# A change to a kernel

A Trainium2 kernel in raw Bass. Each change is traced through the code before it is run; then its result is given, and at the end why.

## The inputs

From the reference program:

~~~python
D_MODEL = 1024
BATCH = 1
SEQ = 128
DEPTH = 2
DEC_BATCH = 1
DEC_SEQ = 1024
PAST_LEN = 256
GRID_W = 64
N_EVEN = (DEPTH + 1) // 2
N_ODD = DEPTH // 2
MOD_CHUNKS = 6
EPS = 1e-6
CONV_DIM = D_MODEL // 2
CONV_W = 3
N_Q_HEADS = 8
N_KV_HEADS = 2
GQA_GROUP = N_Q_HEADS // N_KV_HEADS
HEAD_DIM = (D_MODEL // 2) // N_Q_HEADS
WINDOW = 128
ATTN_BLOCK = 128
ROPE_BASE = 10000.0
AB_IN = 3 * CONV_DIM + (N_Q_HEADS + 2 * N_KV_HEADS) * HEAD_DIM
AB_OUT = CONV_DIM + N_Q_HEADS * HEAD_DIM
GLA_HEADS = 4
GLA_DK = (D_MODEL // 2) // GLA_HEADS
GLA_DV = D_MODEL // GLA_HEADS
GLA_RANK = 16
GLA_GATE_NORM = 16.0
GLA_CHUNK = 64
GLA_IN = 2 * GLA_HEADS * GLA_DK + 2 * GLA_HEADS * GLA_DV + 2 * GLA_RANK
D_FF = 4 * D_MODEL
NEG_INF = -1e30
kernel_name = 'hybrid_diffusion_conv_swa_gla_step'
_drawn_inputs = setup_inputs
def setup_inputs(seed: int = 0) -> dict:
    key = jax.random.key(seed)
    ks = jax.random.split(key, 24)
    f32 = jnp.float32
    def nrm(k, shape, s):
        return jax.random.normal(k, shape, f32) * s
    return {
        'x_prompt': nrm(ks[0], (BATCH, SEQ, D_MODEL), 1.0),
        'x_sample': nrm(ks[1], (DEC_BATCH, DEC_SEQ, D_MODEL), 1.0),
        'cache_k': nrm(ks[2], (DEC_BATCH, N_EVEN, PAST_LEN, N_KV_HEADS, HEAD_DIM), 1.0),
        'cache_v': nrm(ks[3], (DEC_BATCH, N_EVEN, PAST_LEN, N_KV_HEADS, HEAD_DIM), 1.0),
        'state_fwd': nrm(ks[4], (DEC_BATCH, N_ODD, GLA_HEADS, GLA_DK, GLA_DV), 0.5),
        'state_bwd': nrm(ks[5], (DEC_BATCH, N_ODD, GLA_HEADS, GLA_DK, GLA_DV), 0.5),
        'c': nrm(ks[6], (DEC_BATCH, D_MODEL), 1.0),
        'c_ctx': nrm(ks[7], (D_MODEL,), 1.0),
        'mod_w': nrm(ks[8], (DEPTH, D_MODEL, MOD_CHUNKS * D_MODEL), D_MODEL ** -0.5),
        'mod_b': nrm(ks[9], (DEPTH, MOD_CHUNKS * D_MODEL), 0.02),
        'norm_g': 1.0 + nrm(ks[10], (DEPTH, 4, D_MODEL), 0.05),
        'ab_w_in': nrm(ks[11], (N_EVEN, D_MODEL, AB_IN), D_MODEL ** -0.5),
        'conv_w': nrm(ks[12], (N_EVEN, CONV_W, CONV_DIM), CONV_W ** -0.5),
        'attn_sink': nrm(ks[13], (N_EVEN, N_Q_HEADS), 1.0),
        'ab_w_out': nrm(ks[14], (N_EVEN, AB_OUT, D_MODEL), AB_OUT ** -0.5),
        'gla_w_in': nrm(ks[15], (N_ODD, D_MODEL, GLA_IN), D_MODEL ** -0.5),
        'gla_gate_w': nrm(ks[16], (N_ODD, 2, GLA_RANK, GLA_HEADS * GLA_DK), GLA_RANK ** -0.5),
        'gla_gate_b': nrm(ks[17], (N_ODD, 2, GLA_HEADS * GLA_DK), 0.1),
        'gla_norm_g': 1.0 + nrm(ks[18], (N_ODD, GLA_DV), 0.05),
        'gla_w_out': nrm(ks[19], (N_ODD, GLA_HEADS * GLA_DV, D_MODEL), (GLA_HEADS * GLA_DV) ** -0.5),
        'mlp_w1': nrm(ks[20], (DEPTH, D_MODEL, D_FF), D_MODEL ** -0.5),
        'mlp_w2': nrm(ks[21], (DEPTH, D_FF, D_MODEL), D_FF ** -0.5),
    }
def setup_inputs(seed=0):
    import zlib
    import numpy as np
    out = dict(_drawn_inputs(seed))
    spreads = {}
    factors = {'cache_k': 3.552,
     'cache_v': 3.131,
     'state_fwd': 25.86,
     'state_bwd': 29.274,
     'attn_sink': 8.0,
     'gla_norm_g': 8.595}
    for name, (base, spread) in spreads.items():
        noise = np.random.default_rng([zlib.crc32(name.encode()), seed]).standard_normal(out[name].shape)
        drawn = base * np.exp(spread * noise) if base else spread * noise
        out[name] = __import__('jax').numpy.asarray(drawn.astype(out[name].dtype))
    for name, factor in factors.items():
        out[name] = (out[name] * factor).astype(out[name].dtype)
    return out
~~~

## The kernel

This version passes the check below. Parts that the changes do not touch are left out, as marked.

~~~python
from contextlib import ExitStack, contextmanager
import numpy as np
import concourse.bass as bass
from concourse import mybir
ALU = mybir.AluOpType
ACT = mybir.ActivationFunctionType
F32 = mybir.dt.float32
F32R = mybir.dt.float32r
U8 = mybir.dt.uint8
AX_X = mybir.AxisListType.X
P = 128
D = 1024
DC = D // P
TILES = 9
TOK = TILES * P
GROUPS = 3
GT = TILES // GROUPS
GN = GT * P
# ... lines 19 to 28 left out
GH = 4
# ... lines 30 to 33 left out
LEVELS = [64, 32, 16, 8, 4, 2, 1]
SLOTS = 4
# ... lines 36 to 42 left out
    def last(self, sem, lag=0):
        v = self.n.get(sem.name, 0) - lag
        if self.i is not None and self.per.get(sem.name, 0):
            v = self.i * self.per[sem.name] + v
        return v
# ... lines 48 to 50 left out
    add = next
# ... lines 52 to 54 left out
        before = dict(self.n)
# ... lines 56 to 63 left out
def build(nc, io):
    base = 16512
    Q = TILES * D * 4
    RA, RB, RC, RD = (base + i * Q for i in range(4))
    RW = base + 4 * Q
    PANEL = D * 4
    RS = RW + 3 * SLOTS * PANEL
    RK = RS + 9248
    def at(name, shape, dt, offset):
        return nc.alloc_sbuf_tensor_at(name, shape, dt, offset=offset)
# ... lines 74 to 113 left out
    gk = at("gk", [P, TILES, GH, P], F32, RD + Q // 2)
    gv = at("gv", [P, TILES, D], F32, RB)
    bc_f = at("bc_f", [P, TILES, GH, P], F32, RA)
    bc_b = at("bc_b", [P, TILES, GH, P], F32, RC)
# ... lines 118 to 125 left out
    TAIL = 2 * HG
# ... lines 127 to 134 left out
    gate1 = [at("gate10", [P, 2, D], F32, RA + TAIL), at("gate11", [P, 2, D], F32, RC)]
# ... lines 136 to 142 left out
    xn = at("xn", [P, GT, D], F32, RW + 8 * PANEL)
    t_g = at("t_g", [P, D], F32, RW + 11 * PANEL)
    raw = at("raw", [P, SLOTS, DC, P], F32, RW)
    w_hi = at("w_hi", [P, SLOTS, DC, P], F32R, RW + SLOTS * PANEL)
    w_lo = at("w_lo", [P, SLOTS, DC, P], F32R, RW + 2 * SLOTS * PANEL)
    w = RW
# ... lines 149 to 165 stand in the diff
    tot_b = at("tot_b", [P, TILES, GH], F32, RS + 8704)
    dec = at("dec", [P, 2 * TILES, GH], F32, RS + 8864)
    rs4 = at("rs4", [P, TILES, 2, GH], F32, RK + 6304)
# ... lines 169 to 186 left out
    with ExitStack() as ctx:
        ps = ctx.enter_context(nc.psum_tensor("ps", [P, 8, 512], F32))
        psf = ps[:, :, :].rearrange("p b n -> p (b n)")
        def sem(name):
            return ctx.enter_context(nc.semaphore(name))
# ... lines 192 to 211 left out
        act_own = sem("act_own")
# ... lines 213 to 229 left out
        pan_used = sem("pan_used")
# ... lines 231 to 270 left out
        gla_in = sem("gla_in")
# ... lines 272 to 274 left out
        g_ln = sem("g_ln")
        g_neg = sem("g_neg")
        g_sum = sem("g_sum")
        d_ready = sem("d_ready")
        e_ready = sem("e_ready")
        xt_ready = sem("xt_ready")
        gram_ready = sem("gram_ready")
        gram_taken = sem("gram_taken")
# ... lines 283 to 288 left out
        st_ready = sem("st_ready")
# ... lines 290 to 295 left out
        ot_ready = sem("ot_ready")
        gm_hi = sem("gm_hi")
        gm_lo = sem("gm_lo")
        dec_ready = sem("dec_ready")
        gla_free = sem("gla_free")
# ... lines 301 to 303 left out
        def attention_steps():
            out = []
            for b in range(TILES):
                if b == 0:
                    tiles = [("own", 0)]
                else:
                    tiles = [("ctx", 0), ("ctx", 1)] + [("own", t) for t in (b - 1, b, b + 1) if 1 <= t < TILES]
                out += [(b, j, u, tiles) for j in range(4) for u in range(2)]
            return out
        def s_bank(step):
            return psf[:, (3 + 2 * (step % 2)) * 512:(5 + 2 * (step % 2)) * 512]
        O_BANK, MOD_BANK = 2, 7
        LATE = 2 * KINDS * DC - 2 * DC
        def half_panel(w, k):
# ... lines 318 to 323 stand in the diff
        def flat(w):
            return w[:, :, :].rearrange("p c n -> p (c n)")
# ... lines 326 to 328 left out
        def _(sp):
            T = Tally()
            def small(dst, src):
                sp.dma_start(dst, src).then_inc(const_in, 16)
# ... lines 333 to 345 left out
            with T.loop(sp, 2, [(acc_free[b], 1) for b in range(4)]) as i:
                for b in range(4):
                    sp.wait_ge(acc_free[b], T.next(acc_free[b]))
                    sp.sem_inc(sp_gate, 1)
                    sp.dma_start(mod_w[b][:], rows[i, b]).then_inc(mod_landed[b], 16)
            def panel(slot, pieces):
                sp.wait_ge(panel_split, T.next(panel_split))
                sp.sem_inc(sp_gate, 1)
                for dst, src in pieces:
                    sp.dma_start(dst, src).then_inc(raw_landed[slot], 16)
# ... lines 356 to 371 left out
            def feed(pieces):
                s = fed[0] % SLOTS
                fed[0] += 1
                sp.wait_ge(pan_used, T.next(pan_used))
                sp.sem_inc(sp_gate, 1)
                for lo, up, c0, c1, src in pieces:
                    dst = p_raw[s][lo:up, c0:c1] if c1 == DC else p_raw[s][lo:up, :, 0:2 * RANK]
                    sp.dma_start(dst, src).then_inc(pan_in[s], 16)
            def out_rows(layer, c):
                if layer:
                    src = io["gla_w_out"][0][P * c:P * (c + 1), :]
                elif c < CC:
                    src = io["ab_w_out"][0][P * c:P * (c + 1), :]
                else:
                    for u in range(2):
                        r = CONV + 4 * HD * u + HD * (c - CC)
                        yield HD * u, HD * (u + 1), 0, DC, io["ab_w_out"][0][r:r + HD, :].rearrange("p (c n) -> p c n", n=P)
                    return
                yield 0, P, 0, DC, src.rearrange("p (c n) -> p c n", n=P)
# ... lines 391 to 405 left out
            def load_x(layer, n):
                if layer == 0:
                    if n == 0:
                        sp.dma_start(xt[0][:, 0, :], io["x_prompt"][0]).then_inc(x_loaded[0], 16)
                        sp.dma_start(xt[0][:, 1:3, :], io["x_sample"][0, 0:2 * P].rearrange("(t p) d -> p t d", p=P)).then_inc(
# ... lines 411 to 414 left out
                else:
                    sp.dma_start(xt[1][:, 3 * n:3 * n + 3, :], x_d[3 * n:3 * n + 3].rearrange("t p d -> p t d")).then_inc(
                        x_loaded[n], 16)
            def out_panels(layer, first):
                for p in range(first, OP_PANELS):
                    feed(out_rows(layer, p % DC))
                    if p in (3, 5, 7):
                        load_x(layer, (p - 3) // 2)
# ... lines 423 to 443 left out
            feed([(0, P, 0, 1, gla[:, GLA_IN - 2 * RANK:].rearrange("(k p) n -> p k n", p=P))])
            for f in range(8):
                feed([(0, P, 0, DC, columns(gla[:, 0:3 * D], f))])
            for g in range(GROUPS):
                for part in range(1, 3):
# ... lines 449 to 455 stand in the diff
                sp.dma_start(io["y_sample"][0, P * (t - 1):P * t], xt[1][:, t, :]).then_inc(y_last, 16)
            sp.wait_ge(y_last, 48)
        TURNS = [0] + list(range(TILES - 1, 0, -1))
        NL = len(LEVELS)
# ... lines 460 to 468 left out
                        out.append(("S", tile, level))
# ... lines 470 to 476 left out
        FACTORS = len(factor_at)
# ... lines 478 to 493 left out
        def factor(m):
            return ps[:, E_BANK[m % 2], :].rearrange("p (h n) -> p h n", h=GH)
# ... lines 496 to 502 stand in the diff
            gaps = gap_order()
            for r, (kind, tile, level) in enumerate(gaps):
# ... lines 505 to 507 left out
                if kind in ("k0", "q1"):
                    b = bc_b if kind == "q1" else bc_f
                    ref = tot_b[:, tile].unsqueeze(2) if kind == "q1" else b[:, tile, :, P - 1:P]
                    nc.gpsimd.tensor_tensor(out[:], b[:, tile], ref.broadcast_to([P, GH, P]), ALU.subtract).then_inc(d_ready, 1)
                    continue
                n = LEVELS[level]
                if n == 1:
                    f, b, x = halves(bc_f[:, tile], level), halves(bc_b[:, tile], level), halves(out[:], level)
                    nc.gpsimd.tensor_tensor(x[:, :, 0, :], b[:, :, 0, :], b[:, :, 1, :], ALU.subtract)
                    nc.gpsimd.tensor_tensor(x[:, :, 1, :], f[:, :, 1, :], f[:, :, 0, :], ALU.subtract).then_inc(d_ready, 1)
# ... lines 518 to 520 left out
                nc.gpsimd.tensor_tensor(out[:, :, :].rearrange("p h (b m) -> p (h b) m", m=2 * n), v, ref.broadcast_to(v.shape),
                                        ALU.subtract).then_inc(d_ready, 1)
        @block.gpsimd
        def _(pool):
# ... lines 525 to 527 left out
            pool.sem_inc(panel_split, 3)
            def split(slot, pieces=1, width=P):
                pool.wait_ge(raw_landed[slot], T.next(raw_landed[slot], 16 * pieces))
                pool.wait_ge(panel_used, T.next(panel_used))
                nc.gpsimd.tensor_tensor(w_hi[:, slot, :, 0:width], raw[:, slot, :, 0:width],
                                        one1[:].unsqueeze(1).broadcast_to([P, DC, width]), ALU.mult).then_inc(hi_split, 1)
                pool.wait_ge(hi_split, T.next(hi_split))
                nc.gpsimd.tensor_tensor(w_lo[:, slot, :, 0:width], raw[:, slot, :, 0:width],
                                        w_hi[:, slot, :, 0:width].bitcast(F32), ALU.subtract).then_inc(panel_split, 1)
# ... lines 537 to 568 left out
        def _(act):
# ... lines 570 to 579 left out
            def own(ins):
                ins.then_inc(act_own, 1)
                act.wait_ge(act_own, T.next(act_own))
# ... lines 583 to 664 left out
            for it in range(len(steps) + 4):
                if 3 <= it < len(steps) + 3:
                    b, j, u, tiles = steps[it - 3]
# ... lines 668 to 673 left out
                if it >= 4 and steps[it - 4][2] == 1:
                    b, j, u, tiles = steps[it - 4]
# ... lines 676 to 679 left out
                if it < len(steps):
                    b, j, u, tiles = steps[it]
# ... lines 682 to 694 left out
            def panel_hi(pieces=1, width=P):
                s = split[0] % SLOTS
                split[0] += 1
                act.wait_ge(pan_in[s], T.next(pan_in[s], 16 * pieces))
                nc.scalar.activation(p_hi[s][:, :, 0:width], p_raw[s][:, :, 0:width], ACT.Copy).then_inc(pan_hi, 1)
# ... lines 700 to 714 left out
            def turn_take(bank, g, layer, kind, c):
# ... lines 716 to 720 left out
                for lo, up, cond in conds(g):
                    last = nc.scalar.activation(h32[n % 2][:, lo * P:up * P], ps[:, bank, lo * P:up * P], ACT.Identity,
# ... lines 723 to 725 left out
            def gate_take(dst, bank, q):
                act.wait_ge(gate_done, T.next(gate_done))
# ... lines 728 to 742 stand in the diff
                        turn_take(c % 2, 0, layer, 3, c)
                    if p + 2 < OP_PANELS:
                        panel_hi(wide[(p + 2) % DC])
                    else:
                        panel_hi()
            def up_take(layer, i):
# ... lines 749 to 751 left out
                nc.scalar.activation(relu[b][:], ps[:, b, 0:GN], ACT.Relu).then_inc(up_read[b], 1)
# ... lines 753 to 829 left out
            act.wait_ge(hid_lo, GROUPS * NF)
# ... lines 831 to 853 left out
            def og_take(g):
                for t in range(GT):
# ... lines 856 to 858 left out
                    if i >= 2:
                        act.wait_ge(og_out[i % 2], 16 * (i // 2))
# ... lines 861 to 877 stand in the diff
            act.wait_ge(dve_set, 4)
            for d in range(2):
                act.dma_start(gw[d][RANK * d:RANK * (d + 1), :], io["gla_gate_w"][0, d]).then_inc(gla_in, 16)
            for q in range(2 * OP_PANELS):
                if q and q % DC == 0:
# ... lines 883 to 893 stand in the diff
            act.dma_start(st[1][:], io["state_bwd"][0, 0].rearrange("h k v -> k h v")).then_inc(st_in, 16)
            nc.scalar.activation(dec[:, 0:TILES, :], bc_f[:, :, :, P - 1], ACT.Exp, scale=1 / GATE_NORM)
            nc.scalar.activation(dec[:, TILES:2 * TILES, :], tot_b[:], ACT.Exp, scale=1 / GATE_NORM).then_inc(dec_ready, 1)
            for i in range(2):
                act.wait_ge(og_out[i], 16 * ((TILES + 1 - i) // 2))
            def exp_factor(kind, tile, level=0):
                m = factor_at[(kind, tile, level)]
                if m >= 2:
                    act.wait_ge(xt_ready, m - 1)
                s = 1 / GATE_NORM
                out = factor(m)
                if kind in ("k1", "q0"):
                    nc.scalar.activation(out, (bc_b if kind == "k1" else bc_f)[:, tile], ACT.Exp, scale=s).then_inc(e_ready, 1)
                elif kind in ("q1", "k0"):
                    r = gap_at[(kind, tile, 0)]
                    act.wait_ge(d_ready, r + 1)
                    nc.scalar.activation(out, dd[r % 4][:], ACT.Exp, scale=-s).then_inc(e_ready, 1)
# ... lines 911 to 920 left out
            def turn_take_k(bank):
                n = turns[0]
                turns[0] += 1
                act.wait_ge(khn_t, n + 1)
                if n >= 2:
                    act.wait_ge(upd_ready, n - 1)
                nc.scalar.activation(khn[n % 2][:].rearrange("p h n -> p (h n)"), ps[:, bank, :], ACT.Copy).then_inc(khn_ready, 1)
            def o_take(a):
                act.wait_ge(ob_ready, a + 1)
                nc.scalar.activation(o_b[TURNS[a]][:], psf[:, 3 * 512:5 * 512], ACT.Copy).then_inc(ob_taken, 1)
            for a, tile in enumerate(TURNS):
                if tile != 1:
                    exp_factor("k1", tile)
                for level in range(NL):
                    if LEVELS[level] > 1:
                        exp_factor("S", tile, level)
                    if level == 0:
                        if a >= 2:
                            act.wait_ge(ob_ready, a - 1)
# ... lines 940 to 953 stand in the diff
                if tile:
                    exp_factor("q1", tile)
# ... lines 956 to 961 stand in the diff
            def head_norm(tile):
                if tile:
                    act.wait_ge(o_sum, tile)
                for h in range(GH):
                    last = nc.scalar.activation(junk_n[:, h * DV:(h + 1) * DV], o_b[tile][:, h * DV:(h + 1) * DV], ACT.Square,
                                                accum_out=rs4[:, tile, 0, h:h + 1])
                own(last)
                nc.scalar.activation(rs4[:, tile, 1, :], rs4[:, tile, 0, :], ACT.Sqrt, bias=eps[:, 0:1],
                                     scale=1.0 / DV).then_inc(o_sq, 1)
            def gated_hi(tile):
                act.wait_ge(ot_ready, tile + 1)
                for s in range(2):
                    last = nc.scalar.activation(by_parity(m_hi[tile], s), turned_o(s), ACT.Copy, scale=vec2[:, 72 + s:73 + s])
# ... lines 975 to 986 stand in the diff
                        load_og(tile + 1)
# ... lines 988 to 993 stand in the diff
            act.sem_inc(gla_free, 1)
            out_stage(1)
            mlp(1)
            for t in range(GT):
# ... lines 998 to 1001 left out
        def _(dve):
            T = Tally()
            V = nc.vector
            def own(ins):
                ins.then_inc(dve_own, 1)
                dve.wait_ge(dve_own, T.next(dve_own))
# ... lines 1008 to 1010 left out
            for b in range(4):
                dve.sem_inc(acc_free[b], 1)
                T.add(acc_free[b])
            dve.sem_inc(sq_ready, 2)
            T.add(sq_ready, 2)
            dve.sem_inc(conv_m, 3)
            dve.sem_inc(conv_y, 1)
# ... lines 1018 to 1122 left out
            for it in range(len(steps) + 4):
                if 3 <= it < len(steps) + 3:
                    b, j, u, tiles = steps[it - 3]
# ... lines 1126 to 1132 left out
                if it >= 4 and steps[it - 4][2] == 1:
                    b, j, u, tiles = steps[it - 4]
# ... lines 1135 to 1140 left out
                if 1 <= it <= len(steps):
                    b, j, u, tiles = steps[it - 1]
# ... lines 1143 to 1148 left out
                if it < len(steps):
                    b, j, u, tiles = steps[it]
# ... lines 1151 to 1155 left out
                        if what == "own" and b and tile != b:
# ... lines 1157 to 1173 left out
            def panel_lo(width=P):
                s = split[0] % SLOTS
                split[0] += 1
                dve.wait_ge(pan_hi, T.next(pan_hi))
                V.tensor_tensor(p_lo[s][:, :, 0:width], p_raw[s][:, :, 0:width], p_hi[s][:, :, 0:width].bitcast(F32),
                                ALU.subtract).then_inc(pan_lo, 1)
            def post_add(layer, part, g, t):
# ... lines 1181 to 1186 left out
                V.scalar_tensor_tensor(out=t_g[:], in0=acc(t), scalar=r, in1=gate, op0=ALU.mult,
                                       op1=ALU.mult).then_inc(acc_read[t], 1)
# ... lines 1189 to 1193 left out
            def pre_scale(layer, part, g):
                if turned[0]:
                    dve.wait_ge(tr_done, turned[0])
                for t in range(GT):
# ... lines 1198 to 1200 left out
                    own(V.reciprocal(r, st_n[:, layer, 2 * part + 1, 1, i:i + 1]))
                    V.tensor_scalar(xn[:, t, :], xt[layer][:, i, :], r, None, ALU.mult).then_inc(xn_ready, 1)
            turned = [0]
            def turn_split(h, c):
                n = turned[0]
                turned[0] += 1
                dve.wait_ge(tr_read, T.next(tr_read))
# ... lines 1208 to 1215 stand in the diff
                        for t in range(GT):
                            post_add(layer, 0, g - 1, t)
# ... lines 1218 to 1221 left out
                    panel_lo()
            def up_split(layer, i):
                b = i % 2
                dve.wait_ge(up_read[b], T.next(up_read[b]))
                V.tensor_tensor(sqr[b][:], relu[b][:], relu[b][:], ALU.mult).then_inc(sq_ready, 1)
                dve.wait_ge(sq_ready, T.next(sq_ready))
                dve.wait_ge(hid_hi, T.next(hid_hi))
                V.tensor_tensor(hid[layer][b][1][:], sqr[b][:], hid[layer][b][0][:].bitcast(F32), ALU.subtract).then_inc(hid_lo, 1)
# ... lines 1230 to 1283 left out
            for t in range(GT):
                T.add(acc_read[t], 2 * GROUPS)
            for d in range(2):
                V.memset(gw[d][:], 0.0).then_inc(dve_set, 1)
            for p in range(3 + 5):
                panel_lo()
# ... lines 1290 to 1324 stand in the diff
                m = factor_at[(kind, tile, level)]
                a = TURNS.index(tile)
# ... lines 1327 to 1332 left out
                    out, x = xx[level % 2][0 if kind == "S" else 1][:], (gk if kind == "S" else gq)[:, tile]
# ... lines 1334 to 1344 left out
                V.tensor_tensor(out, x, factor(m), ALU.mult).then_inc(xt_ready, 1)
            def place(a, level):
# ... lines 1347 to 1350 left out
                else:
                    dve.wait_ge(gram_taken, NL * a + level)
                V.copy_predicated(att[a % 2][:], masks[:, level, :].bitcast(mybir.dt.int32).unsqueeze(1).broadcast_to([P, GH, P]),
                                  ps[:, (8 * a + 1 + level) % 2, :].rearrange("p (h n) -> p h n", h=GH)).then_inc(gram_taken, 1)
            steps_done = [0]
            def state_step(d, tile):
                dve.wait_ge(upd_ready, steps_done[0] + 1)
                if tile == 0:
                    V.tensor_copy(st[0][:].rearrange("p h v -> p (h v)"), psf[:, 5 * 512:7 * 512]).then_inc(st_ready, 1)
                else:
# ... lines 1361 to 1365 left out
                    last.then_inc(st_ready, 1)
                steps_done[0] += 1
                dve.wait_ge(st_ready, steps_done[0])
            dve.wait_ge(dec_ready, 1)
            for a, tile in enumerate(TURNS):
                if tile != 1:
                    scale("k1", tile)
                for level in range(NL):
                    if LEVELS[level] > 1:
                        scale("S", tile, level)
# ... lines 1376 to 1378 left out
                    elif a:
                        place(a - 1, NL - 1)
# ... lines 1381 to 1387 stand in the diff
                        state_step(1, TURNS[a - 1])
                if tile:
                    scale("q1", tile)
            place(TILES - 1, NL - 1)
            for x in closing(TURNS[-1]):
# ... lines 1393 to 1404 left out
            def gated_lo(tile):
                dve.wait_ge(gm_hi, tile + 1)
# ... lines 1407 to 1409 left out
                last.then_inc(gm_lo, 1)
            dve.wait_ge(ob_taken, TILES)
            dve.wait_ge(st_out, 16)
            for tile in range(TILES):
                if tile:
                    dve.wait_ge(o_ready, tile)
                    V.tensor_tensor(o_b[tile][:], psf[:, 3 * 512:5 * 512], o_b[tile][:], ALU.add).then_inc(o_sum, 1)
# ... lines 1417 to 1419 left out
                    state_step(0, tile)
# ... lines 1421 to 1426 stand in the diff
            for t in range(GT):
                post_add(1, 1, 2, t)
        @block.tensor
        def _(pe):
# ... lines 1431 to 1434 left out
            pe.sem_inc(panel_used, 2)
            def turn(out, in_):
                n = in_.shape[0]
                return M.transpose(out, in_, ident[0:n, 0:n])
            pe.wait_ge(const_in, 16 * N_CONST)
            turn(ps[:, 7, 0:124], rows1[0:124, :])
            turn(ps[:, 7, P:P + 74], rows2[0:74, :]).then_inc(vec_turned, 1)
# ... lines 1442 to 1539 left out
            for it in range(len(steps) + 3):
                if it < len(steps):
                    b, j, u, tiles = steps[it]
# ... lines 1543 to 1550 left out
                        own_t = [t for what, t in tiles if what == "own"]
# ... lines 1552 to 1557 left out
                if 2 <= it < len(steps) + 2:
                    b, j, u, tiles = steps[it - 2]
# ... lines 1560 to 1573 left out
                if it >= 3:
                    b, j, u, tiles = steps[it - 3]
# ... lines 1576 to 1636 left out
            def turn_chunk(bank, c):
                if c == 0:
                    pe.wait_ge(xn_ready, T.next(xn_ready, GT))
# ... lines 1640 to 1646 left out
            def gate_chunk(bank, layer, kind, q):
                if bank in banks:
                    pe.wait_ge(banks[bank][0], banks[bank][1])
                for j in range(4):
                    c = 4 * (q % 2) + j
                    mm = turn(ps[:, bank, j * P:(j + 1) * P], mods[:, layer, kind, c, q // 2:q // 2 + 1].broadcast_to([P, P]))
                mm.then_inc(gate_done, 1)
                T.add(gate_read)
                banks[bank] = (gate_read, T.last(gate_read))
# ... lines 1656 to 1664 stand in the diff
                b = i % 2
                s = next_panel()
# ... lines 1667 to 1712 left out
            parts = [0]
            def part(s, g, width=P):
                b = parts[0] % PARTS
                if parts[0] >= PARTS:
                    pe.wait_ge(part_read[b], parts[0] // PARTS)
# ... lines 1718 to 1742 left out
            for p in range(4, 9):
                s = next_panel()
                for g in range(GROUPS):
                    part(s, g)
                late[0] += 1
            for b in range(PARTS):
                pe.wait_ge(part_read[b], sum(1 for u in range(27) if u % PARTS == b))
# ... lines 1750 to 1770 stand in the diff
                pe.wait_ge(gz_read[b], uses[b])
            turns = [0]
            def turn_k(x, bank):
                turns[0] += 1
                for h in range(GH):
                    last = turn(ps[:, bank, h * P:(h + 1) * P], x[:, h, :])
                last.then_inc(khn_t, 1)
            def update(n, tile):
                pe.wait_ge(khn_ready, n + 1)
                if n:
                    pe.wait_ge(st_ready, n)
                for h in range(GH):
                    last = M.matmul(psf[:, 5 * 512 + DV * h:5 * 512 + DV * (h + 1)], khn[n % 2][:, h, :],
                                    gv[:, tile, DV * h:DV * (h + 1)], start=True, stop=True)
                last.then_inc(upd_ready, 1)
            def gram(a, i, stationary, moving):
                if i < 2 and a:
                    pe.wait_ge(gram_taken, NL * a - 1 + i)
                elif i == 2:
                    pe.wait_ge(diag_ready, a + 1)
                elif i > 2:
                    pe.wait_ge(gram_taken, NL * a + i - 2)
# ... lines 1793 to 1795 left out
            def att_out(a):
                tile = TURNS[a]
                pe.wait_ge(gram_taken, NL * (a + 1))
                if a:
                    pe.wait_ge(ob_taken, a)
                    pe.wait_ge(xt_ready, factor_at[("q1", tile, 0)] + 1)
# ... lines 1802 to 1804 left out
                if a >= 2:
                    pe.wait_ge(st_ready, a)
# ... lines 1807 to 1812 left out
            for a, tile in enumerate(TURNS):
                gram(a, 0, gk[:, tile], gq[:, tile])
                for level in range(NL):
                    pe.wait_ge(xt_ready, factor_at[("M", tile, level)] + 1)
# ... lines 1817 to 1840 stand in the diff
                    pe.wait_ge(ob_taken, TILES)
                    pe.wait_ge(st_in, 32)
                else:
                    pe.wait_ge(o_sum, tile - 1)
                    pe.wait_ge(st_ready, TILES - 1 + tile)
                for h in range(GH):
                    last = M.matmul(psf[:, 3 * 512 + DV * h:3 * 512 + DV * (h + 1)], gq[:, tile, h, :], st[1][:, h, :],
                                    start=True, stop=True)
                last.then_inc(o_ready, 1)
            def turn_o(tile):
                pe.wait_ge(o_nrm, tile + 1)
# ... lines 1852 to 1861 stand in the diff
            for tile in range(TILES):
                if tile:
                    from_state(tile)
                if tile < TILES - 1:
                    update(TILES - 1 + tile, tile)
                if tile + 2 < TILES - 1:
                    turn_k0(tile + 2)
# ... lines 1869 to 1875 stand in the diff
    f32 = np.float32
    quarter = HD // 4
# ... lines 1878 to 1916 left out
~~~

## The check

Each version is built for the chip and then run in the instruction-level simulator with its race detector on. The run must end, and the outputs must be finite and agree with the reference within bounds. A version can fail by a data race, a semaphore race, a deadlock, NaN or inf, wrong values, a read of memory that it has not written, or a refusal by the build. The simulator fills memory that was never written with NaN and refuses most reads of bytes that still belong to an earlier tile.

## Change 1, to the kernel above

~~~diff
--- before.py
+++ after.py
@@ -149,17 +149,17 @@
     st = [at(f"st{i}", [P, GH, DV], F32, w + 4096 * i) for i in range(2)]
     dd = [at(f"dd{i}", [P, GH, P], F32, w + 8192 + 2048 * i) for i in range(4)]
     xx = [[at(f"xx{i}{x}", [P, GH, P], F32, w + 16384 + 4096 * i + 2048 * x) for x in range(2)] for i in range(2)]
-    og = [at(f"og{i}", [P, D], F32, w + 16384 + 4096 * i) for i in range(2)]
+    og = [at(f"og{i}", [P, D], F32, o) for i, o in enumerate((w + 45056, RS))]
     qh = at("qh", [P, GH, P], F32, w + 24576)
     kh = at("kh", [P, GH, P], F32, w + 26624)
     khn = [at(f"khn{i}", [P, GH, P], F32, w + 28672 + 2048 * i) for i in range(2)]
     att = [at(f"att{i}", [P, GH, P], F32, w + 32768 + 2048 * i) for i in range(2)]
-    oo = [at(f"oo{i}", [P, D], F32, o) for i, o in enumerate((w + 36864, w + 8192))]
+    oo = [at(f"oo{i}", [P, D], F32, o) for i, o in enumerate((w + 36864, w + 32768))]
     tile_at = [w + 40960] + [RA + 18432 + 4096 * i for i in range(4)] + [RC + 18432 + 4096 * i for i in range(4)]
     o_b = [at(f"o_b{i}", [P, D], F32, tile_at[i]) for i in range(TILES)]
     m_hi = [at(f"m_hi{i}", [P, DC, P], F32R, tile_at[i]) for i in range(TILES)]
     m_lo = [at(f"m_lo{i}", [P, DC, P], F32R, RB + 4096 * i) for i in range(TILES)]
-    g_x = at("g_x", [P, TOK], F32, w + 32768)
+    g_x = [at(f"g_x{i}", [P, TOK], F32, o) for i, o in enumerate((w + 32768, RA + 18432))]
     g_l = at("g_l", [P, TOK], F32, w + 37376)
     gw = [at("gw0", [2 * RANK, GH * P], F32, w + 41984), at("gw1", [2 * RANK, GH * P], F32, RK + 3104)]
     masks = at("masks", [P, len(LEVELS), P], F32, RS)
@@ -318,6 +318,10 @@
             return w[:, 2 + k % 2].rearrange("p c n -> p (c n)").rearrange("p (a n) -> p a n", a=2)
         def acc(t):
             return psf[:, (2 + 2 * t) * 512:(4 + 2 * t) * 512]
+        Z_FIRST = 12
+        def z_step(q, step):
+            i, s = divmod(q - step - Z_FIRST, 4)
+            return i if s == 0 and 0 <= i < 2 * GH else None
         ACC_AFTER_GLA_IN = 2 * GROUPS + 2 * GROUPS
         UNROLLED = ((26, 16, 16), (26, 4, 4))
         OP_PANELS = GROUPS * DC
@@ -449,7 +453,10 @@
                     for c in range(DC):
                         feed([(0, P, 0, DC, gla[P * c:P * (c + 1), part * D:(part + 1) * D].rearrange("p (c n) -> p c n", n=P))])
             sp.wait_ge(gla_free, 1)
-            out_panels(1, 0)
+            feed(out_rows(1, 0))
+            feed(out_rows(1, 1))
+            sp.wait_ge(gla_free, 2)
+            out_panels(1, 2)
             mlp_panels(1)
             for t in range(6, TILES):
                 sp.wait_ge(x_new, 27 + t + 1)
@@ -496,7 +503,7 @@
         def by_parity(m, s):
             return m[:, :, :].rearrange("p (m s) n -> p m s n", s=2)[:, :, s, :]
         def turned_o(s):
-            return psf[:, 512:3 * 512].rearrange("p (m s n) -> p m s n", s=2, n=P)[:, :, s, :]
+            return psf[:, 0:2 * 512].rearrange("p (m s n) -> p m s n", s=2, n=P)[:, :, s, :]
         def pool_gla(pool):
             pool.wait_ge(g_sum, 2 * GH)
             pool.wait_ge(acc_done[GT - 1], ACC_AFTER_GLA_IN)
@@ -728,15 +735,16 @@
                 nc.scalar.activation(dst[:, q // 2, 512 * (q % 2):512 * (q % 2 + 1)], ps[:, bank, :], ACT.Copy).then_inc(gate_read, 1)
             def out_stage(layer):
                 wide = [1] * CC + [2 - layer] * CC
-                panel_hi()
-                panel_hi()
+                if layer == 0:
+                    panel_hi()
+                    panel_hi()
                 for p in range(OP_PANELS):
                     g, c = p // DC, p % DC
                     if g and c == 0:
                         for t in range(GT):
                             post_square(layer, 0, g - 1, t)
-                    if p < 4:
-                        gate_take(gate1[layer], p % 2, p)
+                    if 4 * layer <= p < 4 * layer + 4:
+                        gate_take(gate1[layer], p % 2, p - 4 * layer)
                     if p == 10:
                         pre_square(layer, 0, 0)
                     if g == 2:
@@ -861,17 +869,20 @@
                     nc.scalar.activation(og_s[i % 2][:], acc(t), ACT.Silu).then_inc(acc_read[t], 1)
                     act.wait_ge(acc_read[t], T.next(acc_read[t]))
                     act.dma_start(og_d[3 * g + t], og_s[i % 2][:]).then_inc(og_out[i % 2], 16)
-            def z_take(i):
-                if i:
-                    act.wait_ge(g_sum, i)
-                for n in range(GROUPS):
+            def z_take(i, parts):
+                if i >= 2:
+                    act.wait_ge(g_sum, i - 1)
+                for n in parts:
                     b = (3 * i + n) % 2
                     act.wait_ge(gz_done[b], T.next(gz_done[b]))
-                    nc.scalar.activation(g_x[:, GN * n:GN * (n + 1)], ps[:, b, 0:GN], ACT.Identity,
+                    nc.scalar.activation(g_x[i % 2][:, GN * n:GN * (n + 1)], ps[:, b, 0:GN], ACT.Identity,
                                          bias=vec2[:, 64 + i:65 + i]).then_inc(gz_read[b], 1)
-            def z_log(i):
+            def z_exp(i):
                 act.wait_ge(g_neg, i + 1)
-                own(nc.scalar.activation(g_l[:], g_l[:], ACT.Exp))
+                nc.scalar.activation(g_l[:], g_l[:], ACT.Exp).then_inc(act_own, 1)
+                T.add(act_own)
+            def z_ln(i):
+                act.wait_ge(act_own, T.last(act_own))
                 nc.scalar.activation(g_l[:], g_l[:], ACT.Ln, bias=1.0).then_inc(g_ln, 1)
             for t in range(GT):
                 T.add(acc_read[t], 2 * GROUPS)
@@ -883,11 +894,14 @@
                     (v_take if q // DC % 2 else og_take)((q // DC - 1) // 2)
                 if q and q < 2 * OP_PANELS - 2:
                     panel_hi()
-                i = (q - 2 * DC) // 4
-                if i >= 0 and q % 4 == 1:
-                    z_take(i)
-                if i >= 0 and q % 4 == 3:
-                    z_log(i)
+                if z_step(q, 2) is not None:
+                    z_take(z_step(q, 2), (0, 1))
+                if z_step(q, 3) is not None:
+                    z_take(z_step(q, 3), (2,))
+                if z_step(q, 4) is not None:
+                    z_exp(z_step(q, 4))
+                if z_step(q, 5) is not None:
+                    z_ln(z_step(q, 5))
             og_take(GROUPS - 1)
             act.wait_ge(g_sum, 2 * GH)
             act.dma_start(masks[:], io["c_masks"]).then_inc(mask_in, 16)
@@ -940,14 +954,14 @@
                         act.wait_ge(gram_ready, 8 * a + 1)
                         nc.scalar.activation(att[a % 2][:].rearrange("p h n -> p (h n)"), ps[:, 0, :], ACT.Copy,
                                              scale=2.0).then_inc(diag_ready, 1)
-                    if level == 2 and a:
-                        o_take(a - 1)
                     exp_factor("M", tile, level)
+                    if level == 0 and a:
+                        turn_take_k(3)
                     if level == 1 and a:
                         for x in closing(TURNS[a - 1]):
                             exp_factor(*x)
-                    if level == 3 and tile != 1:
-                        turn_take_k(3)
+                    if level == 4 and a:
+                        o_take(a - 1)
                     if level == 5 and a == 1:
                         act.wait_ge(st_ready, 1)
                         act.dma_start(io["new_state_bwd"][0, 0].rearrange("h k v -> k h v"), st[0][:]).then_inc(st_out, 16)
@@ -956,6 +970,8 @@
             for x in closing(TURNS[-1]):
                 exp_factor(*x)
             o_take(TILES - 1)
+            act.wait_ge(xt_ready, FACTORS)
+            act.sem_inc(gla_free, 1)
             act.dma_start(st[1][:], io["state_fwd"][0, 0].rearrange("h k v -> k h v")).then_inc(st_in, 16)
             def load_og(tile):
                 act.dma_start(og[tile % 2][:], og_d[tile]).then_inc(og_in[tile % 2], 16)
@@ -975,12 +991,12 @@
                 last.then_inc(gm_hi, 1)
             load_og(0)
             load_og(1)
-            turn_take_k(0)
+            turn_take_k(2)
             turn_take_k(7)
             for tile in range(TILES):
                 head_norm(tile)
                 if tile + 2 < TILES - 1:
-                    turn_take_k((0, 7)[tile % 2])
+                    turn_take_k((2, 7)[tile % 2])
                 if tile:
                     gated_hi(tile - 1)
                     if tile + 1 < TILES:
@@ -988,6 +1004,8 @@
                 if tile == 1:
                     act.wait_ge(st_ready, TILES)
                     act.dma_start(io["new_state_fwd"][0, 0].rearrange("h k v -> k h v"), st[0][:]).then_inc(st_out, 16)
+                if tile >= TILES - 2:
+                    panel_hi()
             gated_hi(TILES - 1)
             act.wait_ge(gm_lo, TILES)
             act.wait_ge(st_out, 32)
@@ -1208,8 +1226,9 @@
                 own(V.tensor_scalar(h[0][:, c, :], h32[n % 2][:], 1.0, None, ALU.mult))
                 V.tensor_tensor(h[1][:, c, :], h32[n % 2][:], h[0][:, c, :].bitcast(F32), ALU.subtract).then_inc(h_ready, 1)
             def out_stage(layer):
-                panel_lo()
-                panel_lo()
+                if layer == 0:
+                    panel_lo()
+                    panel_lo()
                 for p in range(OP_PANELS):
                     g, c = p // DC, p % DC
                     if g and c == 0:
@@ -1290,35 +1309,39 @@
             def z_neg(i):
                 for b in range(2):
                     dve.wait_ge(gz_read[b], sum(1 for u in range(3 * (i + 1)) if u % 2 == b))
-                V.scalar_tensor_tensor(out=g_l[:], in0=g_x[:], scalar=-1.0, in1=g_x[:], op0=ALU.mult,
-                                       op1=ALU.min).then_inc(g_neg, 1)
-            def z_scan(i):
+                x = g_x[i % 2][:]
+                V.scalar_tensor_tensor(out=g_l[:], in0=x, scalar=-1.0, in1=x, op0=ALU.mult, op1=ALU.min).then_inc(g_neg, 1)
+            def z_scan(i, tiles):
                 d, h = i // GH, i % GH
-                dve.wait_ge(g_ln, i + 1)
-                own(V.scalar_tensor_tensor(out=g_x[:], in0=g_x[:], scalar=0.0, in1=g_l[:], op0=ALU.min, op1=ALU.subtract))
-                if d:
-                    V.memset(bc_b[:, :, h, 0:1], 0.0)
-                for tile in range(TILES):
-                    g = g_x[:, tile * P:(tile + 1) * P]
+                x = g_x[i % 2]
+                if tiles[0] == 0:
+                    dve.wait_ge(g_ln, i + 1)
+                    own(V.scalar_tensor_tensor(out=x[:], in0=x[:], scalar=0.0, in1=g_l[:], op0=ALU.min, op1=ALU.subtract))
+                    if d:
+                        V.memset(bc_b[:, :, h, 0:1], 0.0)
+                for tile in tiles:
+                    g = x[:, tile * P:(tile + 1) * P]
                     if d == 0:
                         last = V.tensor_tensor_scan(bc_f[:, tile, h, :], ones[:], g, 0.0, ALU.mult, ALU.add)
                     else:
                         last = V.tensor_tensor_scan(bc_b[:, tile, h, 1:P], ones[:, 0:P - 1], g[:, 0:P - 1], 0.0,
                                                     ALU.mult, ALU.add)
+                if tiles[-1] < TILES - 1:
+                    return
                 if d:
                     own(last)
                     last = V.tensor_tensor(tot_b[:, :, h:h + 1], bc_b[:, :, h, P - 1:P],
-                                           g_x[:].rearrange("p (t n) -> p t n", n=P)[:, :, P - 1:P], ALU.add)
+                                           x[:].rearrange("p (t n) -> p t n", n=P)[:, :, P - 1:P], ALU.add)
                 last.then_inc(g_sum, 1)
             for q in range(2 * OP_PANELS):
                 if q and q < 2 * OP_PANELS - 2:
                     panel_lo()
-                i = (q - 2 * DC) // 4
-                if i >= 0 and q % 4 == 2:
-                    z_neg(i)
-                if i > 0 and q % 4 == 0:
-                    z_scan(i - 1)
-            z_scan(2 * GH - 1)
+                if z_step(q, 3) is not None:
+                    z_neg(z_step(q, 3))
+                if z_step(q, 6) is not None:
+                    z_scan(z_step(q, 6), range(0, 5))
+                if z_step(q, 7) is not None:
+                    z_scan(z_step(q, 7), range(5, TILES))
             dve.wait_ge(g_sum, 2 * GH)
             dve.wait_ge(acc_done[GT - 1], ACC_AFTER_GLA_IN)
             def scale(kind, tile, level=0):
@@ -1381,7 +1404,7 @@
                     if level == 1 and a:
                         for x in closing(TURNS[a - 1]):
                             scale(*x)
-                    if level == 3 and a:
+                    if level == 4 and a:
                         dve.wait_ge(ob_ready, a)
                         if a == 2:
                             dve.wait_ge(st_in, 16)
@@ -1421,6 +1444,8 @@
                 gate_head(tile)
                 if tile:
                     gated_lo(tile - 1)
+                if tile >= TILES - 2:
+                    panel_lo()
             gated_lo(TILES - 1)
             out_stage(1)
             mlp(1)
@@ -1656,9 +1681,13 @@
             def out_stage(layer, lhs):
                 for p in range(OP_PANELS):
                     g, c = p // DC, p % DC
+                    if layer and c == 0:
+                        pe.wait_ge(gm_lo, GT * (g + 1))
                     rows_panel(next_panel(), lambda x, t: lhs(x, 3 * g + t, c), c == 0, c == DC - 1)
-                    if p < 4:
-                        gate_chunk(p % 2, layer, 2, p)
+                    if layer and p == 4:
+                        pe.wait_ge(gm_lo, TILES)
+                    if 4 * layer <= p < 4 * layer + 4:
+                        gate_chunk(p % 2, layer, 2, p - 4 * layer)
                     if g == 2:
                         turn_chunk(c % 2, c)
             def up(layer, g, i):
@@ -1750,21 +1779,24 @@
             for b in (6, 7):
                 pe.wait_ge(*banks.pop(b))
             uses = [0, 0]
-            def z_project(i):
+            def z_project(i, parts):
                 d, h = i // GH, i % GH
-                for n in range(GROUPS):
+                for n in parts:
                     b = (3 * i + n) % 2
                     if uses[b]:
                         pe.wait_ge(gz_read[b], uses[b])
                     uses[b] += 1
                     M.matmul(ps[:, b, 0:GN], gw[d][:, h * P:(h + 1) * P], r_t[:, GN * n:GN * (n + 1)],
                              start=True, stop=True).then_inc(gz_done[b], 1)
-            pe.wait_ge(gla_in, 32)
             for q in range(2 * OP_PANELS):
                 g, c = q // (2 * DC), q % DC
                 rows_panel(next_panel(), lambda x, t: hx[g][x][:, c, t * P:(t + 1) * P], c == 0, c == DC - 1)
-                if q >= 2 * DC and q % 4 == 0:
-                    z_project((q - 2 * DC) // 4)
+                if z_step(q, 0) is not None:
+                    if q == Z_FIRST:
+                        pe.wait_ge(gla_in, 32)
+                    z_project(z_step(q, 0), (0, 1))
+                if z_step(q, 1) is not None:
+                    z_project(z_step(q, 1), (2,))
             for t in range(GT):
                 pe.wait_ge(acc_read[t], acc_uses[t])
             for b in range(2):
@@ -1817,24 +1849,21 @@
                     x = xx[level % 2]
                     gram(a, 1 + level, x[0] if LEVELS[level] > 1 else gk[:, tile], x[1])
                     if level == 1 and a:
+                        update(a - 1, TURNS[a - 1])
                         att_out(a - 1)
-                    if level == 2 and tile != 1:
+                    if level == 5 and tile != 1:
                         pe.wait_ge(xt_ready, factor_at[("k1", tile, 0)] + 1)
                         if a:
                             pe.wait_ge(ob_taken, a)
                         turn_k(kh, 3)
-                    if level == 4 and tile != 1:
-                        update(a, tile)
             att_out(TILES - 1)
             def turn_k0(tile):
                 pe.wait_ge(xt_ready, factor_at[("k0", tile, 0)] + 1)
                 if tile == 0:
-                    pe.wait_ge(gram_taken, NL * TILES)
-                if tile == 1:
                     pe.wait_ge(xt_ready, FACTORS)
                 if tile >= 2:
                     pe.wait_ge(khn_ready, TILES - 1 + tile - 1)
-                turn_k(gk[:, tile], (0, 7)[tile % 2])
+                turn_k(gk[:, tile], (2, 7)[tile % 2])
             def from_state(tile):
                 pe.wait_ge(xt_ready, factor_at[("q0", tile, 0)] + 1)
                 if tile == 1:
@@ -1852,10 +1881,9 @@
                 if tile:
                     pe.wait_ge(gm_lo, tile)
                 else:
-                    pe.wait_ge(xt_ready, FACTORS)
                     pe.wait_ge(gram_taken, NL * TILES)
                 for c in range(DC):
-                    last = turn(psf[:, 512 + c * P:512 + (c + 1) * P], oo[tile % 2][:, c * P:(c + 1) * P])
+                    last = turn(psf[:, c * P:(c + 1) * P], oo[tile % 2][:, c * P:(c + 1) * P])
                 last.then_inc(ot_ready, 1)
             turn_k0(0)
             turn_k0(1)
@@ -1869,7 +1897,7 @@
                 if tile:
                     turn_o(tile - 1)
             turn_o(TILES - 1)
-            pe.wait_ge(gm_lo, TILES)
+            pe.wait_ge(st_ready, 2 * (TILES - 1))
             out_stage(1, lambda x, tile, c: (m_hi, m_lo)[x][tile][:, c, :])
             mlp(1)
 def tables():
~~~

### Trace

1. Hunks in order.
- Layout: `og` moves to w+45056 and RS. `oo[1]` moves to w+32768. `g_x` becomes two buffers, at w+32768 and RA+18432.
- `z_step` and `Z_FIRST = 12` are added.
- SP feeds two `out_rows` panels after `gla_free` 1 and the rest after 2.
- `turned_o` moves to banks 0,1.
- ACT: `out_stage` loses two `panel_hi` calls for layer 1, and its gate chunks shift to p=4..7. `z_take`, `z_exp` and `z_ln` are split. `turn_take_k(3)` goes to level 0 and `o_take` to level 4. A first `gla_free` increment appears. Forward k0 uses banks 2,7. `panel_hi` runs at tiles 7,8.
- DVE: `panel_lo` gets the same shift, `z_scan` is split, and `state_step` moves to level 4.
- PE: `out_stage` gets `gm_lo` waits, z projections are split, `update(a-1)` moves to level 1, `turn_k(kh, 3)` to level 5, k0 banks become 2,7, and `st_ready` 16 is waited for.

2. Trips of `z_step`. For i=0: project q=12,13; take q=14,15; neg q=15; exp 16; ln 17; scan 18,19. For i=3: project 24,25; scan 30,31. For i=7: project 40,41; take 42,43; exp 44; ln 45; scan 46,47. The loop ends at q=47, so all eight finish and `g_sum` reaches 8.

3. Projection banks are `(3 * i + n) % 2`. For i=0 they are 0,1,0. PE at q=13 waits `gz_read[0]` 1, which ACT gives at q=14. ACT q=14 needs only `gz_done` from PE q=12, plus a panel. The prefetch runs two ahead with four slots, so q-panel 16 needs panel 12 used. No cycle. For i=1 the banks are 1,0,1: the waits are `gz_read[1]` 1, `gz_read[0]` 2, then `gz_read[1]` 2 from ACT q=18. That take needs PE q=16 only. For i=7, ACT q=42 waits `g_sum` 6, made by DVE at q=39. Closed. `gla_in` 32 is waited for at q=12, before the first `gw` read.

4. Is `g_x[i % 2]` overwritten while scanned? `z_take(i)` waits `g_sum, i - 1`, so scan i-2 is complete. Is `g_l` overwritten early? `z_neg(i)` is at q=15+4i, and the first half of `z_scan(i-1)`, the only scan part reading `g_l`, is at q=14+4i with `own`. The later half reads only the other `g_x`. Exp to Ln is held by `act.wait_ge(act_own, T.last(act_own))`, and `T.add(act_own)` keeps the count. Closed.

5. Does the second `g_x` or the earlier scan hit a live operand? `g_x[1]` is RA+18432..23040, directly past `bc_f`, which is 9*4*128*4=18432 bytes. The addresses of `hx` are left out. If hx[0] covers that part of RA, its last PE reader is q=15, and `z_take(1)` needs `gz_done` from q=16. PE matmuls complete in program order by the Trainium skill's TensorE page, so that closes. The scan into `bc_f` at q=18 follows `panel_lo` for q-panel 20, whose slot needs panel 16 used. For `bc_b`, the memset is at q=34 and needs panel 32 used, past hx[1]. `o_b[1]` reuses `g_x[1]` only after `g_sum` 8.

6. Split scan: `tiles[0] == 0` does the `own` update and the memset, and the second range 5..8 falls through to the total. `own(last)` precedes the read of `bc_b` at P-1. The first-half scans are older on the same strict FIFO, so the waited increment of `own(last)` covers them too. No missing tile.

7. Backward recurrence. Act takes k at a=1..8, level 0, giving n=0..7. PE turns it at a-1, level 5, after `ob_taken` a-1, supplied by `o_take(a-2)` at ACT level 4 of a-1. For a=1: `khn_ready` 1, `update(0, 0)`, `att_out(0)`, then DVE level 4 waits `ob_ready` 1 and `upd_ready` 1 and writes st[0]; ACT level 5 then waits `st_ready` 1. For a=2: `update(1, 8)` waits `st_ready` 1 and `att_out(1)` precedes the new state. For a=8: `update(7, 2)`, `att_out(7)` with `st_ready` 7, then `state_step` makes 8; `att_out(8)` waits `st_ready` 8. No cycle, and eight steps as before.

8. Bank 3 is shared by kh and the output. `update` waits `khn_ready` n+1, so ACT has read bank 3 before `att_out` writes it in PE order. The next `turn_k(kh, 3)` waits `ob_taken` a. Closed. Banks 5,6 are held by `st_ready` n.

9. Can `scale("k1")` of the next tile overwrite `kh` while PE still turns it at level 5? At level 5 `gram` precedes `turn_k`, so `gram_ready` of gram 6 does not cover the turn. `place` of the last gram would, but it comes after `scale("k1")`. The body of `scale` for k1 is left out, including any `khn_t` wait. This stays an open risk, not a shown fault.

10. Addresses in the forward phase. `oo[1]` takes w+32768..36864, both `att` buffers; their last PE read is `att_out(8)`, and DVE waits `ob_taken` 9 first. `og[1]` covers `masks` (3584 bytes at RS) and 512 more; `load_og` follows `o_take(8)`, hence `gram_taken` 63. The use of those 512 bytes is not printed.

11. Early panels. Feeds of the gla stage are 9+48=57, or 1 modulo 4; if earlier totals are multiples of four, the slots are 1 and 2. The addresses of `p_raw`, `p_hi`, `p_lo` are left out. With 8 KiB per slot, they fill w+8192..24576, exactly `dd` and `xx`. `xt_ready, FACTORS` shows all exponentials read `dd`, and `ob_ready` 9 shows all grams read `xx`. The live `st` (0..8192) and `khn` (28672..32768) stay outside. The address of `junk_n` is also unprinted.

12. Progress of the early panels: ACT tile 7 does `gated_hi(6)` then `panel_hi`; DVE tile 7 does `gated_lo(6)` then `panel_lo`; the same at 8. The two removed calls are replaced by these two. SP resumes at p=2 after `gla_free` 2, and ACT's loop needs p+2 only after that increment.

13. PSUM handover. k0 goes to bank 2 after `FACTORS`; bank 7 follows that wait too. `turn_o` in 0,1 waits `gram_taken` 63, then `gm_lo`. `out_stage` fills banks 2..7: 2 and 7 were read (`khn_ready` 16 in the last update), 3,4 by `o_sum` 8 ahead of `o_nrm` 9, and 5,6 by `st_ready` 2*8=16. Banks 0,1 are written by the gate only at p=4, after `gm_lo` 9, and ACT takes at p=4..7 match. The row panels need tiles 0..2, 3..5 and 6..8, guarded by `gm_lo` 3, 6 and 9. Gate rows are complete before `post_add` at p=8.

14. Weighing: no printed line shows a broken order or count. The riskiest new access is the early DMA into slots 1 and 2 while the forward pass runs, closed by `act.wait_ge(xt_ready, FACTORS)` before the first `gla_free` increment. The weakest point left is `kh` reuse in step 9, resting on unprinted lines, then the unprinted addresses. The forecast is that the version passes.

Verdict before the run: it passes the check (chance of passing: 70 in 100).

### Result

The version passed the check. It also gave the right result on a Trainium2 chip.

## Why change 1 passed

A near version failed with a data race:

~~~text
PsumBankConflict: PSUM bank conflict (core 0): Activation READ(ps) and the earlier PE WRITE(ps) both use PSUM bank 2, partitions 0-31, and nothing orders them: the earlier instruction is PE instruction #9517 and engine Activation is only synchronized with PE instructions through #9516.
Prior Instruction I-19711 :  PE Matmult wait:S[acc_read0]>=12 out=[dt.float32@ps_set+1024:[[4096, 128], [1, 512]]] in=[dt.float32r@p_hi1_155_set:[[1024, 128], [1, 512]], dt.float32r@m_hi0_192_set:[[1024, 128], [1, 128]]] start_tensor_calc=True stop_tensor_calc=False tile_size=(128, 128) tile_position=(0, 0)  update:S[pan_used]++1
[cut]
~~~

From that version to this one:

~~~diff
--- before.py
+++ after.py
@@ -504,5 +504,5 @@
             return m[:, :, :].rearrange("p (m s) n -> p m s n", s=2)[:, :, s, :]
         def turned_o(s):
-            return psf[:, 512:3 * 512].rearrange("p (m s n) -> p m s n", s=2, n=P)[:, :, s, :]
+            return psf[:, 0:2 * 512].rearrange("p (m s n) -> p m s n", s=2, n=P)[:, :, s, :]
         def pool_gla(pool):
             pool.wait_ge(g_sum, 2 * GH)
@@ -744,6 +744,6 @@
                         for t in range(GT):
                             post_square(layer, 0, g - 1, t)
-                    if p < 4:
-                        gate_take(gate1[layer], p % 2, p)
+                    if 4 * layer <= p < 4 * layer + 4:
+                        gate_take(gate1[layer], p % 2, p - 4 * layer)
                     if p == 10:
                         pre_square(layer, 0, 0)
@@ -992,10 +992,10 @@
             load_og(0)
             load_og(1)
-            turn_take_k(0)
+            turn_take_k(2)
             turn_take_k(7)
             for tile in range(TILES):
                 head_norm(tile)
                 if tile + 2 < TILES - 1:
-                    turn_take_k((0, 7)[tile % 2])
+                    turn_take_k((2, 7)[tile % 2])
                 if tile:
                     gated_hi(tile - 1)
@@ -1685,6 +1685,8 @@
                         pe.wait_ge(gm_lo, GT * (g + 1))
                     rows_panel(next_panel(), lambda x, t: lhs(x, 3 * g + t, c), c == 0, c == DC - 1)
-                    if p < 4:
-                        gate_chunk(p % 2, layer, 2, p)
+                    if layer and p == 4:
+                        pe.wait_ge(gm_lo, TILES)
+                    if 4 * layer <= p < 4 * layer + 4:
+                        gate_chunk(p % 2, layer, 2, p - 4 * layer)
                     if g == 2:
                         turn_chunk(c % 2, c)
@@ -1859,10 +1861,8 @@
                 pe.wait_ge(xt_ready, factor_at[("k0", tile, 0)] + 1)
                 if tile == 0:
-                    pe.wait_ge(gram_taken, NL * TILES)
-                if tile == 1:
                     pe.wait_ge(xt_ready, FACTORS)
                 if tile >= 2:
                     pe.wait_ge(khn_ready, TILES - 1 + tile - 1)
-                turn_k(gk[:, tile], (0, 7)[tile % 2])
+                turn_k(gk[:, tile], (2, 7)[tile % 2])
             def from_state(tile):
                 pe.wait_ge(xt_ready, factor_at[("q0", tile, 0)] + 1)
@@ -1882,8 +1882,7 @@
                     pe.wait_ge(gm_lo, tile)
                 else:
-                    pe.wait_ge(xt_ready, FACTORS)
                     pe.wait_ge(gram_taken, NL * TILES)
                 for c in range(DC):
-                    last = turn(psf[:, 512 + c * P:512 + (c + 1) * P], oo[tile % 2][:, c * P:(c + 1) * P])
+                    last = turn(psf[:, c * P:(c + 1) * P], oo[tile % 2][:, c * P:(c + 1) * P])
                 last.then_inc(ot_ready, 1)
             turn_k0(0)
@@ -1899,6 +1898,5 @@
                     turn_o(tile - 1)
             turn_o(TILES - 1)
-            pe.wait_ge(gm_hi, GT)
-            pe.wait_ge(gm_lo, GT)
+            pe.wait_ge(st_ready, 2 * (TILES - 1))
             out_stage(1, lambda x, tile, c: (m_hi, m_lo)[x][tile][:, c, :])
             mlp(1)
~~~

The tightest place is the start of `out_stage(1)`, where output matmuls now begin before tile 8 has been gated. `acc(0)` is banks 2 and 3.

In the near version `turned_o` read `psf[:, 512:3 * 512]`, banks 1 and 2. Before `out_stage`, PE waited only for `gm_hi` and `gm_lo` of 3. `turn_o(8)` itself had already waited for `gm_lo` 8, so the unprotected read is likely `gated_hi(8)`. ACT waits for `ot_ready` 9, likely PE #9516. The `m_hi0` matmul #9517 writes bank 2, and nothing orders it with the ACT read. That is the rule the message states, and the PSUM page gives the same hazard per bank and quadrant.

Here turned tiles sit in `psf[:, 0:2 * 512]`, clear of the accumulators in banks 2 to 7. Banks 0 and 1 are next written by `gate_chunk`, now at p=4 to 7 behind `pe.wait_ge(gm_lo, TILES)`, with ACT's takes shifted alike; `turn_chunk` writes them later, from p=16.

The first k0 turn moves from bank 0 to bank 2 behind `FACTORS`, and `khn_ready` 16 in the last update shows that ACT has read banks 2 and 7. `st_ready` 16 releases banks 5 and 6, and `o_sum` 8, ahead of `o_nrm` 9, releases 3 and 4.

The trace in hindsight. The forecast was right. Step 13 decided it: it gives turned tiles, k0, state and gate their banks and closes each with `gm_lo` 9, `khn_ready` 16, `o_sum` 8 and `st_ready` 16. Step 14 ranked the early panel DMA as riskiest, while the near run broke at the bank handover of step 13.

Step 9 left the `kh` reuse open, and steps 10 and 11 rested on unprinted lines: the 512 bytes past `masks`, `junk_n`, the panel addresses and the guessed 8 KiB per slot. The simulator pass with its race detector shows no race or wrong value there, without confirming the guessed addresses. The chip run gave a right result, which alone proves no ordering.

To carry over. When a matmul stage is started before the last tile has been read out of PSUM, list the banks of its accumulators and of that last read; they must be disjoint (or the quadrants must be), or a wait or barrier that covers the last read, directly or through another engine, must come before the first write to a shared bank.
